# A change to a kernel

A Trainium2 kernel in raw Bass. Each change is traced through the code before it is run; then its result is given, and at the end why.

## The inputs

From the reference program:

~~~python
D_MODEL = 2048
BATCH = 1
SEQ = 256
DEPTH = 1
MIX_WIDTH = D_MODEL
RWKV_WIDTH = MIX_WIDTH // 2
RWKV_HEAD = 64
RWKV_HEADS = RWKV_WIDTH // RWKV_HEAD
DECAY_LORA = 64
AAA_LORA = 64
GATE_LORA = 160
RWKV_LN_EPS = 64e-5
ATT_WIDTH = MIX_WIDTH - RWKV_WIDTH
ATT_HEAD = 128
ATT_HEADS = ATT_WIDTH // ATT_HEAD
ATT_KV_HEADS = 2
IDX_HEADS = 16
IDX_HEAD = 64
TOPK_MAX = 256
Q_BLOCK = 128
ROPE_THETA = 500000.0
N_MEM = 256
CROSS_HEADS = 4
CROSS_HEAD = 128
D_FF = 4 * D_MODEL
NORM_EPS = 1e-5
RWKV_SPLITS = (RWKV_WIDTH, RWKV_WIDTH, RWKV_WIDTH, DECAY_LORA, AAA_LORA, GATE_LORA)
ATT_SPLITS = (ATT_WIDTH, ATT_KV_HEADS * ATT_HEAD, ATT_KV_HEADS * ATT_HEAD,
              IDX_HEADS * IDX_HEAD, IDX_HEAD, IDX_HEADS)
RWKV_COLS = sum(RWKV_SPLITS)
ATT_COLS = sum(ATT_SPLITS)
IN_COLS = RWKV_COLS + ATT_COLS
GRID_W = 64
CTX_LEN = 256
N_MIXERS = 3
N_MOD = 6
EPS = 1e-6
NEG_INF = -1e30
D_FF_2 = 5632
FFN_CONV = 3
CHUNK = 128
A_WIDTH = 2 * D_MODEL
A_GROUPS = 16
NA_HEADS = 16
def setup_inputs(seed=0):
    out = dict(first_inputs(seed))
    for name, value in second_inputs(seed + 1).items():
        if name != "x":
            out[name + "_2"] = value
    return out
def setup_inputs(seed=0):
    import zlib
    import numpy as np
    out = dict(_drawn_inputs(seed))
    spreads = {}
    factors = {'a0': 3.11,
     'k_k': 3.615,
     'lnx_w': 5.928,
     'lnx_b': 6.297,
     'norm_cross': 8.0,
     'norm_mem': 8.0,
     'norm_mlp': 7.546,
     'ffn_conv_b_2': 5.219}
    for name, (base, spread) in spreads.items():
        noise = np.random.default_rng([zlib.crc32(name.encode()), seed]).standard_normal(out[name].shape)
        drawn = base * np.exp(spread * noise) if base else spread * noise
        out[name] = jnp.asarray(drawn.astype(out[name].dtype))
    for name, factor in factors.items():
        out[name] = (out[name] * factor).astype(out[name].dtype)
    return out
~~~

## The kernel

This version passes the check below. Parts that the changes do not touch are left out, as marked.

~~~python
from contextlib import ExitStack
import numpy as np
import concourse.bass as bass
from concourse import mybir
F32 = mybir.dt.float32
F32R = mybir.dt.float32r
I32 = mybir.dt.int32
U8 = mybir.dt.uint8
ALU = mybir.AluOpType
ACT = mybir.ActivationFunctionType
AX_X = mybir.AxisListType.X
P = 128
T = 256
D = 2048
DC = D // P
# ... lines 16 to 23 left out
EPS_1 = 1e-5
# ... lines 25 to 28 left out
IDX_SCALE = 16 ** -0.5 * 64 ** -0.5
# ... lines 30 to 32 left out
COL = {}
# ... lines 34 to 39 left out
    COL[_name] = _n
    _n += _w
NPAR = _n
NT = 47
T_LORA, T_QI, T_Q, T_KA, T_VA, T_K, T_R, T_V = 0, 3, 11, 19, 21, 23, 31, 39
T_KI, R_KI, R_WI = 2, 32, 96
MU_OF = {T_R: 0, T_K: 8, T_V: 16, T_LORA: 24}
MIXED = [0, 1, 2] + list(range(T_K, NT))
C_HALF = float(np.exp(-0.5))
TW = T + 1
C_ID, C_ONES, C_BLK1, C_BLK64, C_ROPE, C_ROPEI, C_DUP, C_DUPR = range(8)
class Steps:
    def __init__(self, sems, names, later=None):
        self.sems, self.names, self.next = sems, names.split(), [0] * len(sems)
        self.later = later.split() if later else self.names
        assert sorted(self.names) == sorted(self.later)
    def order(self, i):
        return self.later if i else self.names
    def wait(self, eng, g, i, name):
        eng.wait_ge(self.sems[g], len(self.names) * i + self.order(i).index(name) + 1)
    def done(self, ins, g, name):
        i, k = divmod(self.next[g], len(self.names))
        assert self.order(i)[k] == name, (self.order(i)[k], name)
        self.next[g] += 1
        ins.then_inc(self.sems[g], 1)
def make_mixers(nc, at, sem, A, K, e):
    proj, par, col, one, ps, ident, act_in = (e[x] for x in "proj par col one ps ident act_in".split())
# ... lines 67 to 84 left out
    W = 9 * K
    OP = OR + 36 * K
# ... lines 87 to 89 left out
    tb = temps("tb", [P, 2, T], OT0, 6 * K, OP, W)
# ... lines 91 to 118 left out
    OW = e["O_ACT"] + 16 * K
    tab = at("tab", [P, 4, T], OW)
# ... lines 121 to 124 left out
    ki2 = at("ki2", [P, T], OA)
# ... lines 126 to 128 left out
    bias = at("bias", [P, 384], e["O_HL"] + 8 * K)
    wi = at("wi", [P, 2, 16], e["O_HL"] + 9 * K + 512)
# ... lines 131 to 146 left out
    lw_in, lw2_in, mk_in, pos_in = sem("lw_in"), sem("lw2_in"), sem("mk_in"), sem("pos_in")
    swapped, kd_in, rt_zero = [sem(f"swapped{g}") for g in range(4)], sem("kd_in"), sem("rt_zero")
    SWAPPED = {}
    for g, names in enumerate((("r2", "q0", "q2", "k0"), ("r3", "q1", "q3"), ("r0",), ("r1",))):
        n = 0
        for name in names:
            n += 64 if name[0] == "r" else 32
# ... lines 154 to 161 stand in the diff
    JD = Steps([sem("sel_d")], "cp " + " ".join(f"m{r}{b} r{r}{b}" for r in range(8) for b in range(2)) + " eq bi")
    JP = Steps([sem("sel_p")], "c0 c1 d0 d1")
    softmax = lambda k: f"sm{k} ma{k} mb{k} ng{k} "
    HD = Steps([sem("att_d")], "".join(softmax(k) for k in range(4)) + "rc0 rc1 rc2 rc3 " + "".join(
        (softmax(k + 4) if k < 4 else "") + (f"rc{k + 3} " if 1 <= k < 5 else "") + f"lo{k} " for k in range(8)))
    HA = Steps([sem("att_a")], "".join(f"ea{k} eb{k} " for k in range(4)) + "pc0 pc1 h0 " + "".join(
        (f"ea{k + 2} eb{k + 2} " if k < 6 else "") + (f"pc{k} " if k < 8 else "") + f"h{k - 1} " for k in range(2, 9)))
    HT = Steps([sem("att_t")], "s0 s1 s2 s3 s4 s5 s6 s7 pt0 " + "".join((f"pt{k + 1} " if k < 7 else "") + f"o{k} " for k in range(8)))
    HP = Steps([sem("att_p")], " ".join(f"na{k} nb{k}" for k in range(8)))
    RWKV_ALL = len(YD.names) * 4
    def sync(sp):
        for g in lanes:
            sp.wait_ge(YD.sems[g], RWKV_ALL)
    def loads(act):
        act.dma_start(blk[:, :, :], A["const"][:, C_BLK1:C_BLK1 + 2, :]).then_inc(mk_in, 16)
        act.dma_start(mk[:, :, :], A["masks"]).then_inc(mk_in, 16)
    def late_loads(act):
        act.dma_start(lwa0[:, :, :, :], A["lora"][0:2].rearrange("n p b c -> p n b c")).then_inc(lw_in, 16)
    def lora_act(act):
        act.wait_ge(e["sh_done"], 3)
        act.activation(proj[0:64, T_LORA, 1:TW], proj[0:64, T_LORA, 1:TW], ACT.Tanh).then_inc(pre_a, 1)
        act.activation(proj[:, T_LORA + 1, 1:TW], proj[:, T_LORA + 1, 1:TW], ACT.Sigmoid).then_inc(pre_a, 1)
        act.activation(proj[0:32, T_LORA + 2, 1:TW], proj[0:32, T_LORA + 2, 1:TW], ACT.Sigmoid).then_inc(pre_a, 1)
    tiles = lambda n: (proj[:, T_R + n, 1:TW], proj[:, T_K + n, 1:TW], proj[:, T_V + n, 1:TW])
    chunks = lambda x: x.rearrange("p (c t) -> p c t", t=CH)
    swap = lambda x: x.rearrange("p (b c t) -> p c b t", b=2, c=2)
    by_head = lambda x: x.rearrange("p (b h f) -> p h b f", b=2, h=2)
    def swap_rows(eng, name, tile):
        g, half, starts = SWAPPED[name][0], 8 if name[0] == "r" else 16, (0, CH) if name[0] == "r" else (0,)
        for a in starts:
# ... lines 192 to 198 stand in the diff
            sp.dma_start(kd[a:a + CH, 0, :], proj[R_KI:R_KI + CH, T_KI, 1:TW]).then_inc(kd_in, 16)
            for to, fr in ((0, 8), (8, 0)):
                sp.dma_start(kd[a + to:a + to + 8, 1, :], proj[R_KI + fr:R_KI + fr + 8, T_KI, 1:TW]).then_inc(kd_in, 16)
        stream(16, 28)
# ... lines 203 to 209 stand in the diff
            k[0] += 1
            pool.wait_ge(tab_p, k[0])
        two_pi = 2 * np.pi
# ... lines 213 to 216 left out
        for x in (rt[0], rt[1], kd):
            pool.memset(x[:, :, :], 0.0).then_inc(rt_zero, 1)
        pool.dma_start(posi[:, :], A["pos"].to_broadcast([P, T])).then_inc(pos_in, 16)
# ... lines 220 to 225 stand in the diff
        def swap_halves(name, tile, last):
            ID.wait(pool, 0, 0, last)
            swap_rows(pool, name, tile)
        for q in (2, 3, 0, 1):
            link(pool.tensor_scalar(ang, tp[:, 2, :], col("inv_freq", q // 2), None, ALU.mult))
# ... lines 231 to 267 left out
    def bank(i, g, what):
        return ps[:, BANKS[i > 0][what](g), :]
    def spread_bank(i, g):
# ... lines 271 to 422 left out
    def index_scalar(act, n):
# ... lines 424 to 437 left out
        if n == 70:
            ID.wait(act, 0, 0, "k0q")
            act.wait_ge(e["sh_done"], MIXED.index(T_K + 1) + 1)
# ... lines 441 to 449 left out
        if n == 88:
            decays_a(act, 0)
        if n == 96:
# ... lines 453 to 460 stand in the diff
    def index_vector(dve, n):
        def d(name, ins, chain=False):
            ID.done(ins, 0, name)
            if chain:
                ID.wait(dve, 0, 0, name)
        def rope(name, tile, cosine):
            x = proj[:, tile:tile + 2, 1:TW]
            g, landed = SWAPPED[name]
            table = lambda q: tab[:, q:q + 1, :].to_broadcast([P, 2, T])
            dve.wait_ge(swapped[g], landed)
# ... lines 471 to 476 stand in the diff
                for b in range(2):
                    s = slice(0, P) if b == 0 else slice(P, 384)
                    d(f"a{j}{hd}{b}", dve.scalar_tensor_tensor(sc[:, s], rel[j % 2][:, hd, s], wi[:, b, 2 * j + hd:2 * j + hd + 1],
# ... lines 480 to 485 stand in the diff
        if n == 32:
            dve.wait_ge(kd_in, 96)
            d("ki1", dve.tensor_tensor(kd[:, 0, :], kd[:, 0, :], tab[:, 2, :], ALU.mult))
            d("ki2", dve.tensor_tensor(kd[:, 1, :], kd[:, 1, :], tab[:, 3, :], ALU.mult), True)
# ... lines 490 to 501 stand in the diff
                for j in js:
                    add_scores(j)
        if n == 62:
# ... lines 505 to 507 left out
        if n == 72:
            dve.wait_ge(mk_in, 32)
            dve.tensor_scalar(omka, col("k_a", 0, RWT), -1.0, 1.0, ALU.mult, ALU.add).then_inc(pre_d, 1)
# ... lines 511 to 530 left out
        def jd(name, ins, chain=False):
# ... lines 532 to 549 left out
    def index_tensor(pe, g, s):
        def scores(j):
            o = score_bank(j)
            for b in range(2):
                for hd in range(2):
                    q = slice(CH * hd, CH * hd + CH)
                    ins = pe.matmul(ps[:, o + hd, b * P:b * P + P * (b + 1)], proj[q, T_QI + j, 1 + b * P:1 + (b + 1) * P],
# ... lines 557 to 563 stand in the diff
                ins = pe.transpose(ps[:, 3, b * P:(b + 1) * P], proj[:, T_KI, 1 + b * P:1 + (b + 1) * P], ident[:, :])
            IT.done(ins, 0, "wt")
        if (g, s) == (4, 0):
            ID.wait(pe, 0, 0, "wi")
        if (g, s) == (4, 3):
            evacuated(4)
            ID.wait(pe, 0, 0, "ki3")
            scores(0)
        if (g, s) == (4, 5):
            ID.wait(pe, 0, 0, "r1q")
            scores(1)
            IA.wait(pe, 0, 0, "rl0")
            scores(2)
        if (g, s) == (5, 0):
            IA.wait(pe, 0, 0, "rl2")
# ... lines 579 to 626 left out
    def pd(dve, i, g, name, ins, chain=False):
# ... lines 628 to 685 left out
        def cd(i, g, name, ins, chain=False):
# ... lines 687 to 733 left out
        def yd_(i, g, name, ins, chain=False):
# ... lines 735 to 767 left out
        def hd_(name, ins, chain=False):
# ... lines 769 to 869 left out
    def spread(pe, out, x):
        for b in range(2):
            for hd in range(2):
                ins = pe.matmul(out[rows(hd), b * P:(b + 1) * P], x[:, 2 * b + hd:2 * b + hd + 1].to_broadcast([P, CH]), ident[:, :],
                         start=True, stop=True)
        return ins
# ... lines 876 to 1122 left out
    return dict(sync=sync, early_swaps=early_swaps, gpsimd=gpsimd, scalar=scalar, vector=vector, tensor=tensor, loads=loads,
                late_loads=late_loads, lora_act=lora_act, index_scalar=index_scalar,
                index_vector=index_vector, index_tensor=index_tensor, lo=HD.sems[0], lo_all=len(HD.names))
def schedule(loop, iters, lens, split, evac, primed=0, ahead=None, aside=None, tail_first=False, early=None, first=None, firsts=3):
    S, R = sum(lens), RING + 1
    due, end = {}, 0
# ... lines 1129 to 1169 left out
def mu_of(j):
    return max((t, j - t + MU_OF[t]) for t in MU_OF if t <= j)[1]
# ... lines 1172 to 1182 left out
        self.n0, self.g0, self.lens, self.iters, self.S = n0, g0, lens, iters, sum(lens)
# ... lines 1184 to 1189 left out
    def tile(self, i, g, t):
        return 4 * self.group(i, g) + t
    def bank(self, g, t):
        return 4 * ((self.g0 + g) % 2) + t
def build(nc, A, out):
    ctx = ExitStack()
    def sem(name):
        return ctx.enter_context(nc.semaphore(name))
    def sems(names):
        return [sem(x) for x in names.split()]
# ... lines 1200 to 1202 left out
    K = 1024
    def at(name, shape, off, dt=F32, end=None):
        size = 4
        for d in shape[1:]:
            size *= d
        assert off + size <= (room if end is None else end), (name, off, size)
        return nc.alloc_sbuf_tensor_at(name, shape, dt, offset=base + off)
    O_RAW, O_HI, O_LO, O_XN, O_ACT, O_P = 16 * K, 32 * K, 48 * K, 64 * K, 96 * K, 128 * K
    O_KV = O_P + (48 * TW * 4 + 31) // 32 * 32
    O_ADA = O_KV + 8 * K
    O_PAR = O_ADA + 8 * K
    O_TMP = O_PAR + (NPAR * 4 + 31) // 32 * 32
# ... lines 1215 to 1218 left out
    xn = at("xn", [P, DC, 2 * T], O_XN, F32R)
    act_in = at("act_in", [P, DC, 2 * T], O_ACT, F32R)
    proj = at("proj", [P, NT, TW], O_P)
    kv = at("kv", [P, 8, T], O_KV)
    adaw = at("adaw", [P, 2, SLOT], O_ADA)
    par = at("par", [P, NPAR], O_PAR)
    hl = at("hl", [P, 4, T], O_TMP)
# ... lines 1226 to 1231 stand in the diff
    zero = at("zero", [P, 1], O_TMP + 11 * K + 576)
    memx = at("memx", [P, DC, T], O_KV)
    sqm = at("sqm", [P, 4, T], O_P)
    ssm = at("ssm", [P, T], O_P + 4 * K)
    nx = at("nx", [P, 2, T], O_P + 5 * K)
    qx = at("qx", [P, 4, T], O_P + 16 * K)
# ... lines 1238 to 1252 left out
    nt = at("nt", [P, 8, 2], O_TMP + 11 * K + 864)
# ... lines 1254 to 1266 left out
    ps = ctx.enter_context(nc.psum_tensor("ps", [P, 8, 512], F32))
    def col(name, j=0, n=1):
        c = COL[name] + j
        return par[:, bass.ds(c, n)] if not isinstance(c, int) else par[:, c:c + n]
    def one(x):
        return x.rearrange("p a c -> p (a c)")
    L, n, g = {}, 0, 0
# ... lines 1274 to 1276 left out
        L[name] = Lin(n, g, lens, it)
# ... lines 1278 to 1283 left out
    FED = ("w_in", "mlp", "a_v", "ffn")
    primed = lambda nm: 2 * RING if nm in FED else RING if nm in AHEAD.values() else int(nm == "mix_out")
    LATE = ("v", "o", "mlp", "a_uo")
# ... lines 1287 to 1294 stand in the diff
    ada_sum, mod_done, c_in, c_done, r_kept = sems("ada_sum mod_done c_in c_done r_kept")
    par_in, const_in, mem_in, mix_in, out_in = sems("par_in const_in mem_in mix_in out_in")
    sq_done, ss_done, stat_done, rt_done, rs_done, rstd_done = sems(
        "sq_done ss_done stat_done rt_done rs_done rstd_done")
    rs2_done, spread_done, xp_done, xh_done, xn_ready = sems("rs2_done spread_done xp_done xh_done xn_ready")
    h_sum, r_done, ah_done, ai_ready, g_done, v_done = sems("h_sum r_done ah_done ai_ready g_done v_done")
    cols_zero, h_normed, fin_done = sems("cols_zero h_normed fin_done")
    nf_in, fg_in, hn_done, sqt_done, scaled_a, scaled_d, turned = sems("nf_in fg_in hn_done sqt_done scaled_a scaled_d turned")
    conv_turned, conv_done, gate_in, based = sems("conv_turned conv_done gate_in based")
    x_t, x_a, x_d = sems("x_t x_a x_d")
    mb_done, sh_done, omu_done = sems("mb_done sh_done omu_done")
    m_t, m_a, m_d = sems("m_t m_a m_d")
    y_done, y_sum, s_done, pads = sems("y_done y_sum s_done pads")
    NORM = {nm: k for k, nm in enumerate(["mix", "mem", "cross", "mlp", "final", "g0", "g1", "out"])}
    SQ, k = {}, 0
    for nm, c in [("mix", 16), ("mem", 16), ("cross", 16), ("mlp", 16)]:
        SQ[nm] = (k, k + c)
# ... lines 1312 to 1327 left out
        return ps[:, L[NEXT[nm]].bank(1, j % 4), 0:T]
    def token_wait(eng, lin, i, g, b):
        if b == 0:
# ... lines 1331 to 1342 stand in the diff
    AI = {"mlp": 0, "a_uo": 64, "ffn": 96, "ffn_tail": 128}
    loaded = []
    def preload(act, func):
        k = len(loaded)
        loaded.append(func)
        act.activation(scr[:, k % 16:k % 16 + 1], zero[:, :], func)
# ... lines 1349 to 1355 stand in the diff
    norm_after = {"mlp": L["mlp"].g0}
    FT = {"ffn": 0, "ffn_tail": 64}
    FC = {"ffn": 0, "ffn_tail": 32}
# ... lines 1359 to 1370 left out
    def cross_exponentials(act):
        for k in range(4):
            XD.wait(act, 0, 0, f"ng{k}")
            for b in range(2):
                XA.done(act.activation(sx[:, k, b, :], score_of(k)[:, b, :], ACT.Exp, bias=stx[:, k, b:b + 1],
                                       scale=nt[:, 7, b:b + 1], accum_out=stx[:, k, 2 + b:3 + b]), 0, f"e{k}{b}")
# ... lines 1377 to 1425 left out
    def cross_values(pe):
        evacuated = lambda b: pe.wait_ge(evac_done, 8 + L["v"].tile(0, 0, 2 * b) + 2)
        def part(k, m):
            return pe.matmul(ps[:, out_bank(k), 0:T], vx[:, k, m, :],
                             pxt[:, k, 2 * m:2 * m + 2, :].rearrange("p a b -> p (a b)"), start=m == 0, stop=m == 1)
# ... lines 1431 to 1439 left out
    v_summed, v_root, v_scaled, w_scaled, mixed, shaped = sems("v_summed v_root v_scaled w_scaled mixed shaped")
# ... lines 1441 to 1481 left out
    def mixing(pe, g, s):
# ... lines 1483 to 1490 left out
        for gr in range(4 * k, 4 * k + 4):
            for q in range(2):
                for c in range(2):
                    ins = pe.matmul(ps[:, mix_bank(k) + gr % 4, (2 * q + c) * P:(2 * q + c + 1) * P],
                                    vtk[:, gr, c, q * P:(q + 1) * P], wsr[c][:, gr, :], start=True, stop=True)
            ins.then_inc(mixed, 1)
# ... lines 1497 to 1506 stand in the diff
              .then_inc(w_landed[r], 16)
        def load_ada(m, r):
            sp.wait_ge(ada_sum, m + 1)
            sp.dma_start(ada_land[r], A["ada"][bass.ds(m, 1), :, :].rearrange("a p c -> (a p) c"))\
              .then_inc(ada_landed[r], 16)
        def stream(n0, n1):
            with sp.Fori(0, (n1 - n0) // 4) as q:
# ... lines 1514 to 1524 stand in the diff
        for r in range(RING):
            load(first + r, r)
        sp.wait_ge(mixer["lo"], mixer["lo_all"])
        def stream_with_ada(n0, m0, count):
            with sp.Fori(0, (count - 4) // 4) as q:
# ... lines 1530 to 1536 left out
        mlp, a_v, uo = L["mlp"], L["a_v"], L["a_uo"]
# ... lines 1538 to 1542 left out
        sp.wait_ge(mixed, 16)
        stream_with_ada(uo.n0 + 64, ADA_MLP + ADA_V, ADA_V)
        stream(L["ffn"].n0, NSLOT)
        for k, (b, c, n, e) in enumerate(OUT):
            sp.wait_ge(scaled_d if e == 0 else scaled_a, 10 + sum(x[3] == e for x in OUT[:k]) + 1)
            sp.dma_start(out[b, :, c:c + n], fin[:, b, c:c + n]).then_inc(out_in, 16)
        sp.wait_ge(out_in, 16 * len(OUT))
    @block.gpsimd
    def _(pool):
        pool.memset(proj[:, :, 0:1], 0.0).then_inc(cols_zero, 1)
        pool.memset(zero[:, :], 0.0).then_inc(cols_zero, 1)
        pool.memset(ones[:, :], 1.0).then_inc(cols_zero, 1)
        def sum_squares(nm):
            n0 = SQ[nm][0]
            if NORM[nm] > 0 and nm != "mem":
# ... lines 1558 to 1565 stand in the diff
                    pool.wait_ge(ss_done, m)
                acc, new, first = (ssm, sqm[:, q % 4, :], q == 0) if nm == "mem" else (ss, tt[:, q % 4, :], q == 0)
                if first:
# ... lines 1569 to 1575 stand in the diff
        def gains_out(k, at):
            pool.wait_ge(ada_sum, 4 + 2 * (at + DC))
            pool.dma_start(gates[k:k + 1, :].rearrange("a (m p) -> p (a m)", p=P), mod[:, at:at + DC],
                           allow_slow_non_contiguous=True).then_inc(gate_in, 16)
        def gains_in(k):
            pool.wait_ge(gate_in, k * GATE_IN + 16)
            pool.dma_start(gate_row[:, :, :].rearrange("p a f -> p (a f)"), gates[k:k + 1, :].to_broadcast([P, D])).then_inc(gate_in, 16)
# ... lines 1583 to 1590 left out
    def _(act):
        loop = looped(act)
        def split(lin):
            def f(i, p):
                r = p % RING
                act.wait_ge(w_landed[r], 16 * (lin.n0 // 4 + i * (lin.S // 4) + p // 4 + 1))
                act.wait_ge(slot_used, lin.slot(i, p) + 1)
                act.activation(whi[:, r, :], raw[:, r, :], ACT.Copy).then_inc(hi_done, 1)
            return f
        def half(lin, i, g, t, last=False):
# ... lines 1601 to 1603 left out
        def squares(src, dst, n0, chunks=range(DC)):
            for j in chunks:
                if j >= 4:
                    act.wait_ge(ss_done, n0 + j - 3)
                act.activation(dst[:, j % 4, :], src[:, j, :], ACT.Square).then_inc(sq_done, 1)
        def norm(nm):
            n = 2 if nm == "final" else 1
            y, x = (nx[:, 1, :], nx[:, 0, :]) if nm == "mem" else (nt[:, 2:2 + n, :], nt[:, 0:n, :])
            act.wait_ge(rt_done, NORM[nm] + n)
            act.activation(y, x, ACT.Sqrt, scale=-2.0).then_inc(rs_done, n)
        def prepare(nm, shift=None, chunks=range(DC), ahead=None):
            dst, x = xn, sqm if nm == "mem" else tt
            for j in chunks:
                if ahead and j in range(3, 14, 2) and (nm == "mix" or j > 4):
                    ahead(0, (j + 1) // 2)
                act.wait_ge(xp_done, XP[nm] + j + 1)
                b = zero[:, :] if shift is None else mod[:, shift + j:shift + j + 1]
                act.activation(dst[:, j, 0:T], x[:, j % 4, :], ACT.Identity, bias=b).then_inc(xh_done, 1)
# ... lines 1622 to 1641 left out
        def token_residual(nm, lin, i, g, b):
# ... lines 1643 to 1653 left out
            act.activation(junk, ht[:, 4 * q:4 * q + 4, b, :], ACT.Square, accum_out=sst[:, 0, b, q:q + 1]).then_inc(sqt_done, 1)
            if nm == "mlp":
                act.wait_ge(hn_done, 2 * q + b + 1)
                junk = tt[:, 2 * b:2 * b + 2, :].rearrange("p a (c f) -> p (a c) f", f=P)
                act.activation(junk, hn[:, b, :, :], ACT.Square, accum_out=sst[:, 1, b, q:q + 1]).then_inc(sqt_done, 1)
        def high_square(i, m):
            act.wait_ge(r_done, AI["mlp"] + 16 * i + m + 1)
            act.activation(act_in[:, m, 0:T], tt[:, m % 4, :], ACT.Square)
            act.activation(tt[:, m % 4, :], tt[:, m % 4, :], ACT.Square).then_inc(ah_done, 1)
        def high(nm, i, m):
            act.wait_ge(r_done, AI[nm] + 16 * i + m + 1)
            act.activation(act_in[:, m, 0:T], tt[:, m % 4, :], ACT.Copy).then_inc(ah_done, 1)
        def run(nm, evac, aside=None, early=None):
            lin = L[nm]
            schedule(unrolled if nm in ("w_in", "a_v", "a_uo") else loop, lin.iters, lin.lens, split(lin), lambda i, g, t: evac(lin, i, g, t),
                     primed(nm), split(L[AHEAD[nm]]) if nm in AHEAD and nm not in LATE else None, aside, nm in TAIL_FIRST, early,
# ... lines 1670 to 1702 stand in the diff
                    half(lin, i, g, t, j == NT - 1)
# ... lines 1704 to 1710 stand in the diff
            mixer["index_scalar"](act, n)
        run("w_in", w_in, index)
        mixer["scalar"](act, split(L["mix_out"]))
        act.wait_ge(mixer["lo"], mixer["lo_all"])
        act.dma_start(one(cbc[:, :, :]), A["crow"].to_broadcast([P, D])).then_inc(c_in, 16)
# ... lines 1716 to 1874 left out
    def _(dve):
# ... lines 1876 to 1880 left out
        def split(lin):
            def f(i, p):
                r = p % RING
                n = lin.slot(i, p)
                dve.wait_ge(hi_done, n + 1)
                dve.tensor_tensor(wlo[:, r, :], raw[:, r, :], whi[:, r, :].bitcast(F32), ALU.subtract)\
                   .then_inc(lo_done, 1)
            return f
# ... lines 1889 to 1903 left out
        def add(lin, i, g, t, dst, count=1):
            dve.wait_ge(hl_done, lin.tile(i, g, t) + 1)
            dve.tensor_tensor(dst, ps[:, lin.bank(g, t), 0:T], hl[:, t, :], ALU.add).then_inc(evac_done, count)
        def norm(nm, eps, eps_then=None):
# ... lines 1908 to 1943 left out
        def scale_of(nm):
            return ps[:, spread_bank[nm], 0:T]
        def prepare(nm, src, gain, shift=None, chunks=range(DC), ahead=None, at_once=False):
            dst, x = xn, sqm if nm == "mem" else tt
            def low(j):
                dve.wait_ge(xh_done, XP[nm] + j + 1)
                s = zero[:, :] if shift is None else mod[:, shift + j:shift + j + 1]
                dve.scalar_tensor_tensor(dst[:, j, T:2 * T], x[:, j % 4, :], s, dst[:, j, 0:T].bitcast(F32),
                                         ALU.add, ALU.subtract).then_inc(xn_ready, 1)
            for j in chunks:
                r = rstd[:, :] if nm == "mem" else scale_of(nm)
                if j == 0 and nm in SPREADS:
                    dve.wait_ge(spread_done, SPREADS.index(nm) + 1)
                if j >= 4:
                    dve.wait_ge(xn_ready, XP[nm] + j - 3)
                dve.scalar_tensor_tensor(x[:, j % 4, :], src[:, j, :], gain(j), r, ALU.mult, ALU.mult)\
                   .then_inc(xp_done, 1)
                if at_once:
                    low(j)
                elif j and (nm != "mix" or j > 2):
                    low(j - 1)
                if ahead and j in range(2, 15, 2) and (nm == "mix" or j > 4):
                    ahead(0, j // 2)
            if j == DC - 1 and not at_once:
                low(j)
# ... lines 1969 to 2010 left out
        def token_residual(nm, lin, i, g, b):
# ... lines 2012 to 2034 left out
            part = tt[:, 2 * b:2 * b + 2, :].rearrange("p a (c f) -> p (a c) f", f=P)
            dve.tensor_tensor(part, y, gate_row[:, 4 * q:4 * q + 4, :], ALU.mult).then_inc(evac_done, 2)
            dve.wait_ge(evac_done, lin.tile(i, g, 2 * b + 1) + 9)
            dve.tensor_tensor(hq, hq, part, ALU.add).then_inc(h_sum, 1)
# ... lines 2039 to 2043 left out
        def low(nm, i, m):
            dve.wait_ge(ah_done, AI[nm] + 16 * i + m + 1)
            dve.tensor_tensor(act_in[:, m, T:2 * T], tt[:, m % 4, :], act_in[:, m, 0:T].bitcast(F32), ALU.subtract)\
               .then_inc(ai_ready, 1)
        def run(nm, evac, aside=None, early=None):
            lin = L[nm]
# ... lines 2050 to 2095 stand in the diff
        def mem_norm(i, p):
            if p == MEM_AT:
                norm("mem", EPS_1)
            if MEM_AT < p <= MEM_AT + DC:
                prepare("mem", memx, lambda j: col("norm_mem", j), None, [p - MEM_AT - 1])
        run("mix_out", lambda lin, i, g, t: residual("mix_out", i, 0)(g)(t), mem_norm)
        def cross_norm(i, p):
            if p == CROSS_AT:
                norm("cross", EPS_1)
            if 5 <= p <= 8:
                for j in range(4 * (p - 5), 4 * (p - 4)):
                    dve.wait_ge(xh_done, XP["cross"] + j + 1)
                    dve.scalar_tensor_tensor(act_in[:, j, T:2 * T], h[:, j, :], col("norm_cross", j), act_in[:, j, 0:T].bitcast(F32),
                                             ALU.mult, ALU.subtract).then_inc(xn_ready, 1)
        run("k", lambda lin, i, g, t: add(lin, i, g, t, kv[:, t, :]), cross_norm)
        dve.sem_inc(xp_done, 16)
# ... lines 2112 to 2158 left out
                dve.tensor_copy(rstd[:, :], scale_of("mlp")).then_inc(r_kept, 1)
# ... lines 2160 to 2251 left out
    def _(pe):
        pe.sem_inc(slot_used, RING)
        def group(lin, i, g, x, ready, aside=None, tiles=4):
# ... lines 2255 to 2319 left out
        def group_by_token(lin, i, g, x, ready=None, aside=None):
# ... lines 2321 to 2349 left out
        def turn(nm, js):
            for j in js:
                if j < DC:
                    pe.wait_ge(scaled_a, SN[nm] + piece_of(j) + 1)
                    pe.wait_ge(scaled_d, SN[nm] + piece_of(j) + 1)
                    if j >= 4:
                        pe.wait_ge(xp_done, XP[nm] + j - 3)
# ... lines 2357 to 2361 left out
        def run(nm, x, ready, aside=None):
            lin = L[nm]
            def body(i, _):
                for g in range(len(lin.lens)):
                    xx, rd = (x(g), ready(i, g)) if callable(x) else (x, ready)
                    group(lin, i, g, xx, rd, aside)
            for i in range(lin.iters):
# ... lines 2369 to 2375 stand in the diff
                pe.matmul(ps[:, b, 0:T], ones[:, :], ssm[:, :], start=True, stop=True).then_inc(stat_done, 1)
                return
            k1 = SQ[nm][1]
            def part(x, j, start=False, stop=False):
                for c in range(2):
                    ins = pe.matmul(ps[:, b + c, 0:1], x[:, c * P:(c + 1) * P], ones[:, 0:1], start=start, stop=stop)
                    if j is not None and c == 0:
# ... lines 2383 to 2394 stand in the diff
            pe.wait_ge(rstd_done, RS[nm])
            for c in range(2):
                ins = pe.transpose(ps[:, b, c * P:(c + 1) * P], nt[:, 4, c:c + 1].to_broadcast([P, P]), ident[:, :])
            ins.then_inc(spread_done, 1)
        pe.wait_ge(cols_zero, 3)
        def warm(n, bank=stat_bank["mix"] + 2):
            for _ in range(n):
                pe.matmul(ps[:, bank, 0:P], ones[:, :], ones[:, :], start=True, stop=True)
        def warm_until(count, lin, before, behind):
            pe.wait_ge(evac_done, 8 + 4 * (lin.g0 - 1))
# ... lines 2405 to 2428 stand in the diff
                pe.wait_ge(mixer["lo"], mixer["lo_all"] - 1)
            if (g, s) == (0, 7):
                pe.wait_ge(mixer["lo"], mixer["lo_all"])
            if (g, s) == (1, 3):
                pe.wait_ge(evac_done, 9 + L["mix_out"].tile(0, 0, 1))
                stat("mem")
            if (g, s) == (2, 0):
                pe.wait_ge(rt_done, NORM["mem"] + 1)
# ... lines 2437 to 2441 left out
        pe.wait_ge(rt_done, NORM["cross"] + 1)
# ... lines 2443 to 2477 left out
        lin = L["mlp"]
# ... lines 2479 to 2487 left out
        lin = L["a_v"]
# ... lines 2489 to 2508 left out
        for nm in ("ffn", "ffn_tail"):
# ... lines 2510 to 2520 left out
def _slots(w, groups):
    rows = w.shape[0]
    outs = []
    for cols in groups:
        parts = [w[:, a:b] for a, b in cols]
# ... lines 2526 to 2532 left out
def _arrays(x):
    f = {k: np.asarray(v) for k, v in x.items()}
    w_in = f["w_in"][0]
# ... lines 2536 to 2556 left out
    stream = np.concatenate(s, 0)
    ada = np.ascontiguousarray(f["ada_w_2"][0].reshape(2, SLOT, 96, P).transpose(2, 0, 3, 1)).reshape(192, P, SLOT)
    par = np.zeros((P, NPAR), np.float32)
# ... lines 2560 to 2571 left out
    mu = f["rwkv_mu"][0]
# ... lines 2573 to 2583 left out
    const = np.zeros((P, 8, P), np.float32)
# ... lines 2585 to 2619 left out
def kernel(**inputs):
# ... lines 2621 to 2624 left out
    A = {k: nc.dram_tensor(f"in_{k}", v.shape, mybir.dt.from_np(v.dtype), kind="ExternalInput").ap()
# ... lines 2626 to 2631 left out
~~~

## The check

Each version is built for the chip and then run in the instruction-level simulator with its race detector on. The run must end, and the outputs must be finite and agree with the reference within bounds. A version can fail by a data race, a semaphore race, a deadlock, NaN or inf, wrong values, a read of memory that it has not written, or a refusal by the build. The simulator fills memory that was never written with NaN and refuses most reads of bytes that still belong to an earlier tile. The race detector takes semaphore waits and drains, with what follows from them, as order. Queue order serves between TensorE's matmuls and transposes, except in the row-tile case below; on another engine it does not order a compute instruction's write after an earlier compute instruction's read, whatever the distance. It also counts as data races, when nothing orders them, two engines on one PSUM bank and 32-partition quadrant, reads included; two matmuls from different row tiles of one tiling mode into one bank and quadrant; and two Pool instructions in which different Q7 cores both read or both write the same 16 partitions, the cores being counted from each operand's start partition. A wait on an engine's compute instruction covers its earlier compute instructions. Most reads of SBUF or PSUM bytes last written under another tensor's name are refused, padding included.

## Change 1, to the kernel above

~~~diff
--- before.py
+++ after.py
@@ -154,8 +154,8 @@
             SWAPPED[name] = (g, n)
     pre_d, pre_a, tab_p = sem("pre_d"), sem("pre_a"), sem("tab_p")
     scored = lambda *js: "".join(f"a{j}{hd}{b} " for j in js for hd in range(2) for b in range(2))
-    ID = Steps([sem("index_d")], "r0u r0t r0q r1u r1t r1q ki1 ki2 ki3 wi z r2u r2t r2q " + scored(0) + "r3u r3t r3q " +
-               scored(1, 2) + "q0u q0t q0q " + scored(3) + "q1u q1t q1q " + scored(4, 5) + "q2u q2t q2q " + scored(6) +
+    ID = Steps([sem("index_d")], "tb1 r0u r0t r0q r1u r1t r1q ki1 ki2 ki3 wi z r2u r2t r2q " + scored(0) + "r3u r3t r3q " +
+               scored(1, 2) + "tb0 q0u q0t q0q " + scored(3) + "q1u q1t q1q " + scored(4, 5) + "q2u q2t q2q " + scored(6) +
                "q3u q3t q3q " + scored(7) + "k0u k0t k0q")
     IA = Steps([sem("index_a")], "s2 s3 s0 s1 rl0 rl1 rl2 rl3 rl4 rl5 rl6 rl7 vt")
     IT = Steps([sem("index_t")], "wt h0 h1 h2 h3 h4 h5 h6 h7 vt")
@@ -192,7 +192,8 @@
             for to, fr in ((a, a + half), (a + half, a)):
                 eng.dma_start(rt[g % 2][to:to + half, :, :], proj[fr:fr + half, tile:tile + 2, 1:TW]).then_inc(swapped[g], 16)
     def early_swaps(sp, stream):
-        stream(4, 16)
+        stream(8, 16)
+        loads(sp)
         sp.wait_ge(rt_zero, 3)
         sp.wait_ge(e["evac_done"], 8 + 4)
         for a in (0, CH):
@@ -203,7 +204,7 @@
         sp.wait_ge(e["evac_done"], 8 + 8)
         swap_rows(sp, "r0", T_QI)
         swap_rows(sp, "r1", T_QI + 2)
-    def gpsimd(pool):
+    def gpsimd(pool, sum_squares):
         k = [0]
         def link(ins):
             ins.then_inc(tab_p, 1)
@@ -220,6 +221,7 @@
         pool.wait_ge(pos_in, 16)
         pool.wait_ge(e["par_in"], 16)
         pool.wait_ge(e["xn_ready"], 16)
+        sum_squares("mix")
         link(pool.tensor_copy(tp[:, 2, :], posi[:, :]))
         ang, rnd = tp[:, 0, :], tp[:, 1, :]
         evacuated = lambda n: pool.wait_ge(e["evac_done"], 8 + 4 * n)
@@ -453,8 +455,11 @@
             turned_a(act, 0)
         if n == 63:
             IT.wait(act, 0, 0, "vt")
-            IA.done(act.activation(proj[:, T_VA:T_VA + 2, 1:TW], ps[:, 1, :].rearrange("p (a b) -> p a b", a=2), ACT.Copy),
-                    0, "vt")
+            for b in range(2):
+                ins = act.activation(proj[:, T_VA:T_VA + 2, 1 + b * P:1 + (b + 1) * P],
+                                     ps[:, 1, :].rearrange("p (a b c) -> p a b c", a=2, b=2)[:, :, b, :], ACT.Copy,
+                                     scale=e["nt"][:, 4, b:b + 1])
+            IA.done(ins, 0, "vt")
     def score_bank(j):
         k, late = (4, 5, 6)[(j > 2) + (j > 5)], j in (1, 2, 4, 5, 7)
         return 4 * ((k - 1) % 2) + (2 if not late or j in (2, 5) else 0)
@@ -471,6 +476,9 @@
             d(name + "u", dve.tensor_tensor(x, x, table(cosine), ALU.mult))
             d(name + "t", dve.tensor_tensor(rt[g % 2][:, :, :], rt[g % 2][:, :, :], table(cosine + 1), ALU.mult), True)
             d(name + "q", dve.tensor_tensor(x, x, rt[g % 2][:, :, :], ALU.add))
+        def scaled_tables(k):
+            d(f"tb{k}", dve.tensor_tensor(tab[:, 2 * k:2 * k + 2, :], tab[:, 2 * k:2 * k + 2, :],
+                                          e["rmix"][:, :].unsqueeze(1).to_broadcast([P, 2, T]), ALU.mult), True)
         def add_scores(j):
             IA.wait(dve, 0, 0, f"rl{j}")
             for hd in range(2):
@@ -480,6 +488,7 @@
                                                                sc[:, s], ALU.mult, ALU.add), b == 1)
         if n == 30:
             IA.wait(dve, 0, 0, "s3")
+            scaled_tables(1)
             rope("r0", T_QI, 2)
         if n == 31:
             rope("r1", T_QI + 2, 2)
@@ -490,12 +499,17 @@
             d("ki3", dve.tensor_tensor(ki2[:, :], kd[:, 0, :], kd[:, 1, :], ALU.add))
         if n == 33:
             IT.wait(dve, 0, 0, "wt")
-            d("wi", dve.tensor_scalar(wi[:, :, :], ps[:, 3, 0:T].rearrange("p (a b) -> p a b", a=2)[:, :, R_WI:R_WI + 16], IDX_SCALE,
-                                      None, ALU.mult))
+            for b in range(2):
+                ins = dve.tensor_scalar(wi[:, b, :], ps[:, 3, b * P + R_WI:b * P + R_WI + 16], IDX_SCALE, e["nt"][:, 4, b:b + 1],
+                                        ALU.mult, ALU.mult)
+            d("wi", ins)
             d("z", dve.memset(sc[:, :], 0.0), True)
         for at_n, name, tile, table in ((38, "r2", T_QI + 4, 2), (40, "r3", T_QI + 6, 2), (46, "q0", T_Q, 0),
                                         (48, "q1", T_Q + 2, 0), (54, "q2", T_Q + 4, 0), (56, "q3", T_Q + 6, 0)):
             if n == at_n:
+                if name == "q0":
+                    IA.wait(dve, 0, 0, "s1")
+                    scaled_tables(0)
                 rope(name, tile, table)
         for at_n, js in ((39, (0,)), (41, (1, 2)), (47, (3,)), (49, (4, 5)), (55, (6,)), (57, (7,))):
             if n == at_n:
@@ -557,7 +571,7 @@
                                     ki2[q, 0:P * (b + 1)], start=True, stop=True)
             IT.done(ins, 0, f"h{j}")
         evacuated = lambda n: pe.wait_ge(e["evac_done"], 8 + 4 * n)
-        if (g, s) == (3, 2):
+        if (g, s) == (3, 5):
             evacuated(3)
             pe.wait_ge(pre_a, 3)
             for b in range(2):
@@ -1226,6 +1240,7 @@
     tt = at("tt", [P, 4, T], O_TMP + 4 * K)
     ss = at("ss", [P, T], O_TMP + 8 * K)
     rstd = at("rstd", [P, T], O_TMP + 9 * K)
+    rmix = at("rmix", [P, T], O_P + NT * TW * 4, end=O_KV)
     ident = at("ident", [P, P], O_TMP + 10 * K)
     ones = at("ones", [P, P], O_TMP + 10 * K + 512)
     mod = at("mod", [P, 96 + 2 * DC], O_TMP + 11 * K)
@@ -1287,8 +1302,8 @@
     THEN = {"o": "mlp", "mlp": "a_v", "a_uo": "ffn"}
     TAIL_FIRST = ("v", "o", "mlp", "a_uo")
     w_landed = [sem(f"w_landed{r}") for r in range(RING)]
-    x_in = [sem(f"x_in{q}") for q in range(5)]
-    xsq_a, xsq_d, xsum_d, xsum_t = sems("xsq_a xsq_d xsum_d xsum_t")
+    x_in = [sem(f"x_in{q}") for q in range(8)]
+    gains_mix_in, r_mix_kept, times_r = sems("gains_mix_in r_mix_kept times_r")
     ada_landed = [sem(f"ada_landed{r}") for r in range(4)]
     hi_done, lo_done, slot_used, tile_done, hl_done, evac_done = sems(
         "hi_done lo_done slot_used tile_done hl_done evac_done")
@@ -1331,12 +1346,13 @@
             eng.wait_ge(tile_done, 3 * lin.group(i, g) + 3)
         else:
             eng.wait_ge(slot_used, lin.slot(i, lin.ends[g]) + RING)
-    stat_bank = {nm: L[ph].bank(0, 0) for nm, ph in [("mix", "w_in"), ("mlp", "mlp")]}
+    stat_bank = {"mix": L["w_in"].bank(1, 0), "mlp": L["mlp"].bank(0, 0)}
     stat_bank["mem"], stat_bank["cross"] = L["mix_out"].bank(0, 1), L["q"].bank(0, 0)
     SPREADS = ["mix", "mlp"]
     spread_bank = {nm: 4 - 4 * (stat_bank[nm] // 4) + 1 for nm in SPREADS}
     stat_bank["mlp"] = L["mlp"].bank(1, 0)
     spread_bank["mlp"] = stat_bank["mlp"] + 2
+    spread_bank["mix"] = stat_bank["mix"] + 2
     RS = {"mix": 4, "mem": 8, "cross": 12, "mlp": 16, "g0": 22, "g1": 26, "out": 30}
     def sums_h(nm, i):
         return nm != "ffn" and isinstance(i, int) and i == L[nm].iters - 1
@@ -1349,7 +1365,7 @@
     def apart(eng):
         eng.nop(nofuse=True)
     mixer = make_mixers(nc, at, sem, A, K, dict(O_HI=O_HI, O_ACT=O_ACT, O_KV=O_KV, proj=proj, par=par,
-                                                col=col, one=one, ps=ps, ident=ident, act_in=act_in,
+                                                col=col, one=one, ps=ps, ident=ident, act_in=act_in, rmix=rmix, nt=nt,
                                                 evac_done=evac_done, apart=apart, preload=preload, memx=memx, mem_in=mem_in, par_in=par_in,
                                                 O_HL=O_TMP, O_RAW=O_RAW, O_ADA=O_ADA, xn_ready=xn_ready, sh_done=sh_done,
                                                 p_done=8 + 4 * 12))
@@ -1497,10 +1513,10 @@
     block = ctx.enter_context(nc.Block())
     @block.sync
     def _(sp):
-        for q, (a, b) in enumerate(((0, 4), (4, 8), (8, 12), (12, 14), (14, 16))):
-            sp.dma_start(h[:, a:b, :], A["xT"][:, a:b, :]).then_inc(x_in[q], 16)
-        sp.wait_ge(x_in[2], 16)
-        sp.dma_start(ident[:, :], A["const"][:, C_ID, :]).then_inc(const_in, 16)
+        first_cols = COL["norm_mix"] + DC
+        sp.dma_start(par[:, 0:first_cols], A["par"][:, 0:first_cols]).then_inc(gains_mix_in, 16)
+        def load_x(q):
+            sp.dma_start(h[:, 2 * q:2 * q + 2, :], A["xT"][:, 2 * q:2 * q + 2, :]).then_inc(x_in[q], 16)
         def load(n, r):
             sp.wait_ge(lo_done, n + 1)
             sp.dma_start(raw[:, r, :], A["stream"][bass.ds(n, 1), :, :].rearrange("a p c -> (a p) c"))\
@@ -1514,11 +1530,19 @@
                 for r in range(4):
                     load(n0 + 4 * q + r, r)
         first = L["mix_out"].n0
-        load(0, 0)
-        sp.dma_start(par[:, :], A["par"]).then_inc(par_in, 16)
-        for r in range(1, 4):
+        for r in range(4):
+            load_x(r)
             load(r, r)
-        mixer["loads"](sp)
+        load_x(4)
+        load_x(5)
+        load(4, 0)
+        load_x(6)
+        load(5, 1)
+        load_x(7)
+        load(6, 2)
+        sp.dma_start(par[:, first_cols:NPAR], A["par"][:, first_cols:NPAR]).then_inc(par_in, 16)
+        load(7, 3)
+        sp.dma_start(ident[:, :], A["const"][:, C_ID, :]).then_inc(const_in, 16)
         mixer["early_swaps"](sp, stream)
         stream(28, first)
         mixer["sync"](sp)
@@ -1558,8 +1582,7 @@
                 pool.wait_ge(stat_done, 1 if nm == "cross" else NORM[nm])
             if nm == "mem":
                 pool.wait_ge(stat_done, 1)
-                pool.sem_inc(ss_done, 16)
-            for m in range(n0, SQ[nm][1] - (0 if nm in ("mem", "cross") else 4)):
+            for m in range(n0, SQ[nm][1] - (4 if nm == "mlp" else 0)):
                 q = m - n0
                 pool.wait_ge(sq_done, m + 1)
                 if m:
@@ -1569,7 +1592,7 @@
                     pool.tensor_copy(acc[:, :], new).then_inc(ss_done, 1)
                 else:
                     pool.tensor_tensor(acc[:, :], acc[:, :], new, ALU.add).then_inc(ss_done, 1)
-        mixer["gpsimd"](pool)
+        mixer["gpsimd"](pool, sum_squares)
         sum_squares("mem")
         sum_squares("cross")
         sum_squares("mlp")
@@ -1670,33 +1693,25 @@
                      split(L[THEN[nm]]) if nm in THEN else None, 3 if nm == "o" else 2)
         act.wait_ge(cols_zero, 2)
         preload(act, ACT.Sqrt)
-        for q in range(4):
-            buf = (tt, hl)[q % 2]
-            act.wait_ge(x_in[q], 16)
-            if q >= 2:
-                act.wait_ge(xsum_t, 2 * q - 2)
-            for t in (0, 1, 2) if q < 3 else (0, 2):
-                if q == 3 and t == 2:
-                    act.wait_ge(x_in[4], 16)
-                act.activation(buf[:, t, :], h[:, 4 * q + t, :], ACT.Square).then_inc(xsq_a, 1)
-        act.sem_inc(sq_done, 16)
-        norm("mix")
-        split(L["w_in"])(0, 0)
-        prepare("mix", chunks=range(2))
-        split(L["w_in"])(0, 1)
-        prepare("mix", chunks=range(2, DC), ahead=split(L["w_in"]))
-        act.wait_ge(par_in, 16)
+        act.wait_ge(gains_mix_in, 16)
+        for s in range(8):
+            act.wait_ge(x_in[s], 16)
+            for j in (2 * s, 2 * s + 1):
+                act.activation(xn[:, j, 0:T], h[:, j, :], ACT.Identity, bias=zero[:, :], scale=col("norm_mix", j)).then_inc(xh_done, 1)
+            split(L["w_in"])(0, s)
+        def previous(j):
+            c = MIXED.index(j)
+            if c >= 4:
+                act.wait_ge(sh_done, c - 3)
+            act.wait_ge(times_r, c + 1)
+            r = slice(0, R_KI if j == T_KI else P)
+            act.activation(tt[r, c % 4, :], proj[r, j, 0:T], ACT.Identity, bias=zero[r, :], scale=col("mu", mu_of(j))[r])\
+               .then_inc(mb_done, 1)
         def w_in(lin, i, g, t):
             def before(t):
                 j = 8 * i + 4 * g + t
-                if j in MIXED:
-                    c = MIXED.index(j)
-                    if c >= 4:
-                        act.wait_ge(sh_done, c - 3)
-                    act.wait_ge(evac_done, lin.tile(i, g, t) + 9)
-                    r = slice(0, R_KI if j == T_KI else P)
-                    act.activation(tt[r, c % 4, :], proj[r, j, 0:T], ACT.Identity, bias=zero[r, :], scale=col("mu", mu_of(j))[r])\
-                       .then_inc(mb_done, 1)
+                if j in MIXED[3:]:
+                    previous(j)
             def high_half(t):
                 j = 8 * i + 4 * g + t
                 if j < NT:
@@ -1704,7 +1719,15 @@
             staged(t, high_half, before)
         def index(i, p):
             n = 16 * i + p
-            if n == 20:
+            if 8 <= n < 16:
+                squares(h, tt, 0, range(2 * n - 16, 2 * n - 14))
+            if n == 24:
+                act.wait_ge(par_in, 16)
+                norm("mix")
+            if n == 27:
+                for j in MIXED[:3]:
+                    previous(j)
+            if n == 30:
                 mixer["lora_act"](act)
             if n == 60:
                 mixer["late_loads"](act)
@@ -2050,46 +2073,57 @@
             schedule(unrolled if nm in ("w_in", "mlp", "a_v", "a_uo") else loop, lin.iters, lin.lens, split(lin), lambda i, g, t: evac(lin, i, g, t),
                      primed(nm), split(L[AHEAD[nm]]) if nm in AHEAD and nm not in LATE else None, aside, nm in TAIL_FIRST, early,
                      split(L[THEN[nm]]) if nm in THEN else None, 3 if nm == "o" else 2)
-        for q in range(4):
-            buf = (tt, hl)[q % 2]
-            dve.wait_ge(x_in[q], 16)
-            for k, t in enumerate((1, 3) if q == 3 else (3,)):
-                if q == 3 and t == 3:
-                    dve.wait_ge(x_in[4], 16)
-                dve.tensor_tensor(buf[:, t, :], h[:, 4 * q + t, :], h[:, 4 * q + t, :], ALU.mult).then_inc(xsq_d, 1)
-                if q == 3:
-                    dve.wait_ge(xsq_d, 4 + k)
-                    dve.wait_ge(xsq_a, 10 + k)
-                    dve.tensor_tensor(buf[:, 2 * k, :], buf[:, 2 * k, :], buf[:, t, :], ALU.add).then_inc(xsum_d, 1)
-            if q < 3:
-                for k in range(2):
-                    dve.wait_ge(xsq_a, 3 * q + 2 + k)
-                    dve.wait_ge(xsq_d, q + 1)
-                    dve.tensor_tensor(buf[:, 2 * k, :], buf[:, 2 * k, :], buf[:, 2 * k + 1, :], ALU.add).then_inc(xsum_d, 1)
-        norm("mix", EPS_1)
-        dve.wait_ge(par_in, 16)
-        prepare("mix", h, lambda j: col("norm_mix", j), chunks=range(1), at_once=True)
-        prepare("mix", h, lambda j: col("norm_mix", j), chunks=range(1, 2), at_once=True)
-        split(L["w_in"])(0, 0)
-        prepare("mix", h, lambda j: col("norm_mix", j), chunks=range(2, DC), ahead=split(L["w_in"]))
+        dve.wait_ge(gains_mix_in, 16)
+        for s in range(8):
+            for j in (2 * s, 2 * s + 1):
+                dve.wait_ge(xh_done, j + 1)
+                dve.scalar_tensor_tensor(xn[:, j, T:2 * T], h[:, j, :], col("norm_mix", j), xn[:, j, 0:T].bitcast(F32),
+                                         ALU.mult, ALU.subtract).then_inc(xn_ready, 1)
+            split(L["w_in"])(0, s)
+        dve.sem_inc(xp_done, 16)
         dve.wait_ge(cols_zero, 2)
-        dve.tensor_scalar(col("omu", 0, 27), col("mu", 0, 27), -1.0, 1.0, ALU.mult, ALU.add).then_inc(omu_done, 1)
-        dve.wait_ge(omu_done, 1)
+        def mixed(j):
+            dve.wait_ge(mb_done, MIXED.index(j) + 1)
+            r = slice(0, R_KI if j == T_KI else P)
+            x = proj[r, j, 1:TW]
+            dve.scalar_tensor_tensor(x, x, col("omu", mu_of(j))[r], tt[r, MIXED.index(j) % 4, :], ALU.mult, ALU.add)\
+               .then_inc(sh_done, 1)
+        def by_rstd(j):
+            r = slice(0, R_KI if j == T_KI else P)
+            dve.wait_ge(evac_done, j + 9)
+            dve.tensor_tensor(proj[r, j, 1:TW], proj[r, j, 1:TW], rmix[r, :], ALU.mult).then_inc(times_r, 1)
+        def norm_beside(n):
+            if n == 8:
+                dve.wait_ge(par_in, 16)
+                dve.tensor_scalar(col("omu", 0, 27), col("mu", 0, 27), -1.0, 1.0, ALU.mult, ALU.add).then_inc(omu_done, 1)
+                dve.wait_ge(omu_done, 1)
+            if n == 24:
+                norm("mix", EPS_1)
+            if n == 27:
+                dve.wait_ge(spread_done, 1)
+                dve.tensor_copy(rmix[:, :], scale_of("mix")).then_inc(r_mix_kept, 1)
+                dve.wait_ge(r_mix_kept, 1)
+                for j in MIXED[:3]:
+                    by_rstd(j)
+            if n == 28:
+                for j in MIXED[:3]:
+                    mixed(j)
         def w_in(lin, i, g, t):
             def mix(t):
                 j = 8 * i + 4 * g + t
-                if j in MIXED:
-                    dve.wait_ge(mb_done, MIXED.index(j) + 1)
-                    r = slice(0, R_KI if j == T_KI else P)
-                    x = proj[r, j, 1:TW]
-                    dve.scalar_tensor_tensor(x, x, col("omu", mu_of(j))[r], tt[r, MIXED.index(j) % 4, :], ALU.mult, ALU.add)\
-                       .then_inc(sh_done, 1)
+                if j in MIXED[3:]:
+                    mixed(j)
             def whole(t):
                 j = 8 * i + 4 * g + t
                 if j < NT:
                     add(lin, i, g, t, proj[:, j, 1:TW], 2 if j == NT - 1 else 1)
+                if j in MIXED[3:]:
+                    by_rstd(j)
             staged(t, whole, mix)
-        run("w_in", w_in, lambda i, p: mixer["index_vector"](dve, 16 * i + p))
+        def beside_w_in(i, p):
+            norm_beside(16 * i + p)
+            mixer["index_vector"](dve, 16 * i + p)
+        run("w_in", w_in, beside_w_in)
         dve.wait_ge(sh_done, len(MIXED))
         mixer["vector"](dve, split(L["mix_out"]))
         dve.wait_ge(mem_in, 16)
@@ -2369,7 +2403,7 @@
                 body(i, i == lin.iters - 1)
         def stat(nm, after=None, parts=("ss", 12, 13, 14, 15)):
             b = stat_bank[nm]
-            pe.wait_ge(ss_done, SQ[nm][1] - (0 if nm in ("mem", "cross") else 4))
+            pe.wait_ge(ss_done, SQ[nm][1] - (4 if nm == "mlp" else 0))
             if after is not None:
                 pe.wait_ge(evac_done, 4 * after + 2)
             if nm == "mem":
@@ -2383,12 +2417,12 @@
                         ins.then_inc(ss_done, 1)
                 return ins
             if "ss" in parts:
-                ins = part(ss, None, True, nm == "cross")
-            for j in range(12, 16) if nm != "cross" else ():
+                ins = part(ss, None, True, nm != "mlp")
+            for j in range(12, 16) if nm == "mlp" else ():
                 if j in parts:
                     pe.wait_ge(sq_done, k1 - 15 + j)
                     ins = part(tt[:, j % 4, :], j, False, j == 15)
-            if nm == "cross" or 15 in parts:
+            if nm != "mlp" or 15 in parts:
                 ins.then_inc(stat_done, 1)
         def spread(nm):
             b = spread_bank[nm]
@@ -2405,24 +2439,22 @@
             warm(before, lin.bank(0, 3))
             pe.wait_ge(rt_done, count)
             warm(behind, lin.bank(0, 3))
-        warm(12)
-        for k in range(8):
-            pe.wait_ge(xsum_d, k + 1)
-            x = (tt, hl)[k // 2 % 2][:, 2 * (k % 2), :]
-            for c in range(2):
-                ins = pe.matmul(ps[:, stat_bank["mix"] + c, 0:1], x[:, c * P:(c + 1) * P], ones[:, 0:1], start=k == 0, stop=k == 7)
-            ins.then_inc(stat_done if k == 7 else xsum_t, 1)
-            if k in (1, 3, 5):
-                warm(3)
-        warm(5)
-        pe.wait_ge(const_in, 16)
-        spread("mix")
-        warm(7)
+        warm(20)
         lin = L["w_in"]
+        def beside_w_in(g, s):
+            if (g, s) == (2, 3):
+                pe.wait_ge(evac_done, 8 + 4 * 2)
+                stat("mix")
+            if (g, s) == (2, 6):
+                pe.wait_ge(const_in, 16)
+                spread("mix")
+            if (g, s) == (3, 0):
+                pe.wait_ge(r_mix_kept, 1)
+            mixer["index_tensor"](pe, g, s)
         for i in range(lin.iters):
             for g in range(2):
                 group(lin, i, g, xn, (xn_ready, XP["mix"]) if i + g == 0 else None,
-                      lambda g, s: mixer["index_tensor"](pe, 2 * i + g, s), min(4, NT - 8 * i - 4 * g))
+                      lambda g, s: beside_w_in(2 * i + g, s), min(4, NT - 8 * i - 4 * g))
         mixer["tensor"](pe)
         def mem_norm(g, s):
             if (g, s) == (0, 0):
~~~

### Trace

**Step 1. Hunks, in order.**
- `ID` gains `tb1` first and `tb0` before `q0u`.
- `early_swaps`: `stream(8, 16)`, then `loads(sp)` (blk, mk, `mk_in`).
- `gpsimd` takes `sum_squares` and runs `"mix"` before its tables (`ss`, `tt`, `ss_done`).
- `vt`: two ACT copies from bank 1 with `scale=nt[:,4,b]`.
- `scaled_tables(k)`: `tab` times `rmix`. `wi` is now two ops with an `nt` scalar.
- The T_KI transposes move from (3,2) to (3,5), bank 3.
- `rmix` is new. `x_in` has 8 semaphores. New semaphores: `gains_mix_in`, `r_mix_kept`, `times_r`.
- Mix stat moves to banks 4 and 5, spread to bank 6.
- SP: `par` loaded in two parts, `x` interleaved with weights 0 to 7, `ident` last.
- Pool and PE stat counts: only `mlp` keeps the 4 split off.
- ACT/DVE: `xn` holds h·gain without rstd; norm at n=24, rmix at n=27, mixing of tiles 0–2 at n=27/28, lora at n=30.
- PE: `beside_w_in` with stat (2,3), spread (2,6), wait (3,0).

**Step 2. Does rmix fit?** It starts at O_P + 47·257·4 = O_P+48316 and takes 1024 bytes, ending at 49340. O_KV is O_P + 48·257·4 = O_P+49344, already a multiple of 32. The assert holds with 4 bytes over, and proj ends exactly where rmix starts. The start is 4-byte aligned, as the Trainium skill asks of an fp32 operand. It is not a multiple of 32; nothing printed demands that of `alloc_sbuf_tensor_at`.

**Step 3. Start-up loads.** `load(4,0)` needs `lo_done` 5, taking four as the initial allowance as the passing `load(0,0)` implies. It thus needs DVE's split 0, which needs ACT's split 0 after `x_in[0]`; both were issued earlier by SP. Trip s=4: ACT needs `x_in[4]`, issued before `load(4,0)`, then `slot_used` 5, so PE slot 0 must finish. By then chunks 0 to 7 of `xn` are ready, more than two per slot. Last: `load(7,3)` needs split 3, and split 7 needs PE slot 3. No cycle. `par_in` and `ident` are behind loads that all complete.

**Step 4. Can a reader of the first part of `par` be unguarded?** ACT and DVE wait `gains_mix_in` themselves. Pool waits `par_in` and `xn_ready` 16, and the latter follows DVE's gains wait. Closed. `zero` as bias is behind `cols_zero` 2.

**Step 5. xn hazards.** ACT writes hi and increments `xh_done`; DVE waits j+1, computes h·g − hi, and increments `xn_ready`. DVE has no own `x_in` wait, but `xh_done` follows it. `xp_done` gets its 16 by `sem_inc`, so later XP offsets stand.

**Step 6. Square counts.** ACT increments `sq_done` 16 times at n=8..15, replacing `sem_inc(sq_done, 16)`. For j≥4 it waits `ss_done` j−3, so Pool has read `tt[j%4]`. Pool increments `ss_done` 16 times, and the `mem` `sem_inc` of 16 is removed; mem still ends at 32. PE's mix stat waits 16 and takes only `ss` with start and stop, since `nm != "mlp"`. `stat_done` rises once, as before.

**Step 7. Does delaying Pool's tables overwrite `posi`?** `ss` lies at O_TMP+8K, where `bias` also lies. The places of `posi` and `tp` are among lines left out, so an overlap cannot be decided here.

**Step 8. PSUM.** `L["w_in"].bank(1,0)` is bank 4 if g0 is 0, as the first phase implies. Warm writes bank 6 ahead of everything else. At (2,3) PE waits `evac_done` 16, so groups 0 and 1 are evacuated, and group 2 writes banks 0–3. Stat in 4 and 5, spread in 6: disjoint from the group 2 evacuation. Group 3 takes 4–7; (3,0) waits `r_mix_kept`, which covers DVE's copy from bank 6 and its earlier norm reads. This needs the aside to precede the slot's matmuls; `(4,0)` with `wi` on bank 3 relies on the same placement.

**Step 9. Deadlock around n=24.** Split n waits `slot_used` n+1, that is slots up to n−4 done.
- Stat at slot 19 needs group 1 evacuated. The old transposes at slot 26 needed group 2 by about n=29, so group 1 comes by about n=21; split 23 is the first to need slot 19.
- Norm at n=24 needs at most slot 20.
- Spread at slot 22 waits for that norm; split 26 is the first to need slot 22.
- n=27 needs at most slot 23; PE slot 24 waits for its copy.
- Lora at n=30 needs slots to 26; slot 29 waits `pre_a` 3. DVE waits `wt` at n=33, whose split needs slot 29.

The open case is a group 2 evacuation scheduled before the n=24 aside. ACT would then wait for tiles that PE cannot end. Group 2's slots end at 23 and `R = RING + 1` points to a later due step, but the scheduler body is left out.

**Step 10. Mixing chain.** DVE: `spread_done`, copy, wait `r_mix_kept`, then `by_rstd` with `evac_done` j+9. ACT `previous` waits `times_r` c+1, writes `tt[c%4]`, and increments `mb_done`; `mixed` waits that, so its own in-place RAW and the WAR against ACT are ordered. For c=0..2, Pool's last `tt` reads are before stat, spread and `times_r`. Middle trip, c=4: `sh_done` 1 frees `tt[0]`. Last, j=46, c=26: evac value 55 against a double increment to 56.

**Step 11. Is the scale applied once everywhere?** Lora, k, r and v get `by_rstd`; T_KI only on rows 0:32. Index q and index k use scaled `tab[2:4]`, including swapped halves. `q0..q3` and `k0` use scaled `tab[0:2]`. Index weights get `nt[:,4,b]` by token, and `va` gets it after transposition: view `(a b c)` with b=2, c=128 gives [P,2,128] on both sides. Each path carries exactly one rstd.

**Step 12. Table scaling order.** `tb1` runs after IA `s3`, so s2 and s3 are done; `tb0` after `s1`. Both chain on ID before the rope reads. Call order r0 (30), …, scored 1,2 (41), tb0 and q0 (46) matches the names, so the `Steps` assert holds. Neither table is used before its scaling in printed lines.

**Step 13. nt and ident.** DVE reads `nt[:,4]` at n=33 after `spread_done`, which followed `rstd_done`; ACT at n=63 is behind IT `vt` from the same PE. `ident` at (3,5) is behind `const_in` at (2,6). `wi`'s completion sits on its second op, which covers the first.

**Step 14. Late blk/mk loads.** Printed use waits `mk_in` 32 at n=72. SP then waits `rt_zero` 3, which Pool signals before `sum_squares`, and group 0's evacuation, so no new cycle arises.

**Step 15. Weighing.** No certain fault appears. The riskiest access is group 3 reusing bank 6 after the spread; `pe.wait_ge(r_mix_kept, 1)` closes it. Left open are the hidden scheduler's due step and `posi`'s place. The forecast is a pass.

Verdict before the run: it passes the check (chance of passing: 77 in 100).

### Result

The version was refused by the build.

~~~text
AssertionError: SBUF tensor rmix_63 offset=195900 not aligned to 32
  line 2660, in kernel: build(nc, A, out)
  line 1243, in build: rmix = at("rmix", [P, T], O_P + NT * TW * 4, end=O_KV)
  line 1223, in at: return nc.alloc_sbuf_tensor_at(name, shape, dt, offset=base + off)
~~~

## Trying a fix

The message refuses `rmix` because its offset, 195900, is not a multiple of 32. The new line places it at `O_P + NT * TW * 4`, and 47 * 257 * 4 = 48316, which leaves 28 over 32. With `O_P` at 131072 that implies a `base` of 16512, itself a multiple of 32, so the remainder comes from this line alone. Step 2 saw the remainder but took the allocator to accept it. The repair has to round the start up to 48320, as `O_KV` and `O_TMP` are already rounded. The tile's 1024 bytes then end at 49344, exactly `O_KV`, so the spare row still holds it. The change adds no other placement, and the other printed offsets with explicit numbers are multiples of 32.

~~~diff
--- before.py
+++ after.py
@@ -1241,5 +1241,5 @@
     ss = at("ss", [P, T], O_TMP + 8 * K)
     rstd = at("rstd", [P, T], O_TMP + 9 * K)
-    rmix = at("rmix", [P, T], O_P + NT * TW * 4, end=O_KV)
+    rmix = at("rmix", [P, T], O_P + (NT * TW * 4 + 31) // 32 * 32, end=O_KV)
     ident = at("ident", [P, P], O_TMP + 10 * K)
     ones = at("ones", [P, P], O_TMP + 10 * K + 512)
~~~

The start becomes 195904, a multiple of 32, and the tile ends exactly at `O_KV`, which the assertion in `at` allows. The four bytes skipped follow `proj`, so neither `proj` nor `memx` is touched. No count or wait changes. The build stopped before any instruction ran, so a fault in the left-out scheduler's order around n=24, or in the place of `posi` and `tp`, may still show; the printed chains look closed. Chance of passing: 77 in 100.

The patched version passed the check.

The run confirms that the build takes the rounded start and that the whole change then passes the check; the patched version was not run on a chip. The patch cures the fault for the check. It gives up nothing: `rmix` keeps its shape, and no wait or count moves, so no order is added. No other printed placement needs the same mend. The hunks were tested only together, so none is proven alone.

## Why change 1 failed

The rule comes from the allocation call itself: as called here, `nc.alloc_sbuf_tensor_at` refuses an SBUF tensor whose start is not a multiple of 32 bytes. The helper `at` compares only the end with a limit and passes the start on unchecked. Before the change no printed tensor started directly behind `proj`: the next printed one, `kv`, starts at `O_KV`, which is rounded up to 32.

On a chip. The build refuses this version, so no program exists and nothing reaches a chip.

The trace in hindsight. Step 2 went wrong. It found the right offset and saw that it was "not a multiple of 32", then closed on "nothing printed demands that of `alloc_sbuf_tensor_at`". The absence of a stated rule was taken as permission. Element alignment, the rule it cited, is what the Trainium skill requires of an operand's start address; a start that meets it can still be one that the allocator refuses.

The printed code pointed to the rule. The steps to `O_KV` and `O_TMP` are each rounded by `+ 31) // 32 * 32`, and the odd-looking offsets 576 and 864 behind `zero` and `nt` are 18·32 and 27·32. The rounding of `O_KV` happens to change nothing, since 49344 is 32·1542, yet it shows what the author guarded. The 4 spare bytes that step 2 counted were the very slack needed to align `rmix`.

Step 15's "No certain fault appears" inherits this. The patched version keeps every other hunk of the change, so the scheduler and `posi` doubts left open in steps 7 and 9 did not fail the check there.

To carry over. When a change places a new tensor by hand with `alloc_sbuf_tensor_at`, take its start offset modulo 32 as well as its end against the limit. Rounding to 32 in the neighbouring offsets is a sign that the builder asks for it.
